# A change to a kernel

A Trainium2 kernel in Tile. Each change is traced through the code before it is run; then its result is given, and at the end why.

## The inputs

From the reference program:

~~~python
D_MODEL = 1024
BATCH = 1
SEQ = 2048
DEPTH = 1
CHUNK = 64
D_MLSTM = D_MODEL // 2
D_POOL = D_MODEL - D_MLSTM
N_HEADS = 4
HEAD_DIM = D_MLSTM // N_HEADS
CONV_WIDTH = 4
POOL_WINDOWS = (2, 4, 8, 16)
N_POOL_GROUPS = len(POOL_WINDOWS)
POOL_GROUP_DIM = D_POOL // N_POOL_GROUPS
N_EXPERT_GROUPS = 4
EXPERTS_PER_GROUP = 8
N_EXPERTS = N_EXPERT_GROUPS * EXPERTS_PER_GROUP
TOP_K = 2
D_EXPERT = D_MODEL // 2
MOE_BLOCK = 128
EPS = 1e-6
COL_U = 0
COL_V = COL_U + D_MLSTM
COL_O = COL_V + D_MLSTM
COL_I = COL_O + D_MLSTM
COL_F = COL_I + N_HEADS
COL_P = COL_F + N_HEADS
IN_COLS = COL_P + D_POOL
kernel_name = "hybrid_mlstm_pool_hmoe_block"
_drawn_inputs = setup_inputs
def setup_inputs(seed: int = 0) -> dict:
    key = jax.random.key(seed)
    ks = jax.random.split(key, 28)
    L = DEPTH
    def nrm(k, shape, scale):
        return jax.random.normal(k, shape, jnp.float32) * scale
    return {
        'x': nrm(ks[0], (BATCH, SEQ, D_MODEL), 1.0),
        'c': nrm(ks[1], (BATCH, D_MODEL), 1.0),
        'ada_w': nrm(ks[2], (L, D_MODEL, 6 * D_MODEL), D_MODEL ** -0.5),
        'ada_b': nrm(ks[3], (L, 6 * D_MODEL), 0.02),
        'norm1_g': 1.0 + nrm(ks[4], (L, D_MODEL), 0.02),
        'w_in': nrm(ks[5], (L, D_MODEL, IN_COLS), D_MODEL ** -0.5),
        'conv_w': nrm(ks[6], (L, CONV_WIDTH, D_MLSTM), CONV_WIDTH ** -0.5),
        'conv_b': nrm(ks[7], (L, D_MLSTM), 0.02),
        'w_q': nrm(ks[8], (L, N_HEADS, HEAD_DIM, HEAD_DIM), HEAD_DIM ** -0.5),
        'w_k': nrm(ks[9], (L, N_HEADS, HEAD_DIM, HEAD_DIM), HEAD_DIM ** -0.5),
        'b_igate': nrm(ks[10], (L, N_HEADS), 0.1),
        'b_fgate': jnp.linspace(3.0, 6.0, N_HEADS, dtype=jnp.float32)[None, :] + nrm(ks[11], (L, N_HEADS), 0.1),
        'mlstm_norm_g': 1.0 + nrm(ks[12], (L, D_MLSTM), 0.02),
        'mlstm_skip': 1.0 + nrm(ks[13], (L, D_MLSTM), 0.1),
        'w_pool': nrm(ks[14], (L, N_POOL_GROUPS, POOL_GROUP_DIM, POOL_GROUP_DIM), POOL_GROUP_DIM ** -0.5),
        'b_pool': nrm(ks[15], (L, D_POOL), 0.02),
        'pool_scale': 1.0 + nrm(ks[16], (L, D_POOL), 0.1),
        'w_out': nrm(ks[17], (L, D_MODEL, D_MODEL), D_MODEL ** -0.5),
        'norm2_g': 1.0 + nrm(ks[18], (L, D_MODEL), 0.02),
        'w_router_group': nrm(ks[19], (L, D_MODEL, N_EXPERT_GROUPS), D_MODEL ** -0.5),
        'b_router_group': nrm(ks[20], (L, N_EXPERT_GROUPS), 0.01),
        'w_router_expert': nrm(ks[21], (L, D_MODEL, N_EXPERTS), D_MODEL ** -0.5),
        'b_router_expert': nrm(ks[22], (L, N_EXPERTS), 0.01),
        'w_expert_gate': nrm(ks[23], (L, N_EXPERTS, D_MODEL, D_EXPERT), D_MODEL ** -0.5),
        'w_expert_up': nrm(ks[24], (L, N_EXPERTS, D_MODEL, D_EXPERT), D_MODEL ** -0.5),
        'w_expert_down': nrm(ks[25], (L, N_EXPERTS, D_EXPERT, D_MODEL), D_EXPERT ** -0.5),
        'final_g': 1.0 + nrm(ks[26], (D_MODEL,), 0.02),
    }
def setup_inputs(seed=0):
    import zlib
    import numpy as np
    out = dict(_drawn_inputs(seed))
    spreads = {}
    factors = {'b_igate': 200.0,
     'mlstm_norm_g': 3.791,
     'b_pool': 3.513,
     'b_router_group': 14.089,
     'b_router_expert': 15.047,
     'final_g': 21.64,
     'norm2_g': 2.682}
    for name, (base, spread) in spreads.items():
        noise = np.random.default_rng([zlib.crc32(name.encode()), seed]).standard_normal(out[name].shape)
        drawn = base * np.exp(spread * noise) if base else spread * noise
        out[name] = jnp.asarray(drawn.astype(out[name].dtype))
    for name, factor in factors.items():
        out[name] = (out[name] * factor).astype(out[name].dtype)
    return out
~~~

## The kernel

This version passes the check below. Parts that the changes do not touch are left out, as marked.

~~~python
from contextlib import ExitStack
import concourse.bass as bass
import concourse.tile as tile
from concourse import mybir
from concourse.bass import ds
from concourse._compat import with_exitstack
F32 = mybir.dt.float32
F32R = mybir.dt.float32r
BF16 = mybir.dt.bfloat16
I32 = mybir.dt.int32
AF = mybir.ActivationFunctionType
OP = mybir.AluOpType
# ... lines 13 to 15 left out
P = 128
T = 2048
D = 1024
# ... lines 19 to 22 left out
NE = 32
# ... lines 24 to 30 left out
CAP = T
# ... lines 32 to 35 left out
NB = 3
SF = 2
SR = P // 2
# ... lines 39 to 41 left out
def row_ap(ap, n, parts=P):
    return bass.AP(tensor=ap.tensor, offset=ap.offset, ap=[[0, parts], [1, n]])
@with_exitstack
def body(ctx, tc, x, c, ada_w, ada_b, norm1_g, w_in, conv_w, conv_b, w_q, w_k, b_igate, b_fgate,
         mlstm_norm_g, mlstm_skip, w_pool, b_pool, pool_scale, w_out, norm2_g, w_rg, b_rg, w_re, b_re,
         w_eg, w_eu, w_ed, final_g, out):
    nc = tc.nc
    V, S, G, PE, SP = nc.vector, nc.scalar, nc.gpsimd, nc.tensor, nc.sync
# ... lines 50 to 54 left out
    table = dram.tile([NE * CAP, 2], F32, name="table")
    const = ctx.enter_context(tc.tile_pool(name="const", bufs=1))
# ... lines 57 to 63 left out
    G.iota(base_e, pattern=[[CAP, NE]], base=0, channel_multiplier=0, allow_small_or_imprecise_dtypes=True)
    carry = const.tile([P, NE], F32, name="carry")
    V.memset(carry, 0.0)
    slots = const.tile([P, NB, 2, NE], F32, name="slots")
    gts = [slots[:, b, 1, :] for b in range(NB)]
    gix = [const.tile([P, NE], I32, name=f"gix{b}") for b in range(NB)]
    six = [const.tile([P, NE], I32, name=f"six{b}") for b in range(NB)]
    lim = const.tile([P, NE], F32, name="lim")
    pay_l = const.tile([P, 2, 2, 2], F32, name="pay_l")
    si_l = const.tile([P, 2, 2], I32, name="si_l")
    place = const.tile([NE, NB, NE], F32, name="place")
# ... lines 75 to 82 stand in the diff
            G.iota(place[:, b, at], pattern=[[step, n]], base=first_rank, channel_multiplier=0,
                   allow_small_or_imprecise_dtypes=True)
    def full_at(q):
        return rank_at[q] < N_FULL
    def half_at(q):
        return N_FULL <= rank_at[q] < N_FULL + N_HALF
    def open_at(q):
        return q != NE - 1 and (rank_at[q] < OPEN_HALF or N_FULL + N_HALF <= rank_at[q] < OPEN_NONE or q < SF)
    ecol = const.tile([P, 1], F32, name="ecol")
    G.iota(ecol, pattern=[[0, 1]], base=0, channel_multiplier=1, allow_small_or_imprecise_dtypes=True)
    def indices(b, cols, pin=lambda i: i):
        tok = slots[:, b, 0, cols]
        pin(V.tensor_scalar(gix[b][:, cols], tok, float(T - 1), None, op0=OP.min))
# ... lines 96 to 99 left out
    cnts = const.tile([P, NE], F32, name="cnts")
    last_scatter = []
    def rsqrt(pool, v, shape, name, pin=lambda i: i):
# ... lines 103 to 105 left out
        for _ in range(3):
# ... lines 107 to 114 left out
    with ExitStack() as actx:
# ... lines 116 to 132 left out
        first(SP.dma_start(cc, c.rearrange("b (p j) -> p (b j)", p=P)))
# ... lines 134 to 147 left out
        def ada_sum(six, a, slow=False):
            for j in range(KT):
                w = wk.tile([P, D], F32, name="adaw", tag="x1", bufs=NT)
                first(SP.dma_start(w, aw[:, j, six * D:(six + 1) * D]))
# ... lines 152 to 171 left out
        def ada_row(six, dst, g, slow=False):
            yield from ada_sum(six, dst, slow)
            for _ in range(6 if slow else 0):
                yield
            for hf in range(2):
                s = slice(hf * 512, hf * 512 + 512)
                b = wk.tile([P, 512], F32, name="adab", tag="xrh", bufs=3)
                SP.dma_start(b, row_ap(ada_b[0, six * D + hf * 512:six * D + hf * 512 + 512], 512))
# ... lines 180 to 182 left out
                if g is not None:
                    gr = wk.tile([P, 512], F32, name="adag", tag="z", bufs=1)
                    SP.dma_start(gr, row_ap(g[hf * 512:hf * 512 + 512], 512))
                    V.scalar_tensor_tensor(dst[:, s], dst[:, s], 1.0, gr, op0=OP.add, op1=OP.mult)
                yield
        def ada_rest():
# ... lines 189 to 192 left out
            SP.dma_start(modd[0:1, :], A2[0:1, :])
            yield from ada_row(3, B2, None, True)
            SP.dma_start(modd[1:2, :], B2[0:1, :])
            gate_f = wk.tile([P, D], F32, name="gate_f", tag="h2T", bufs=1)
            yield from ada_row(5, gate_f, None, True)
            SP.dma_start(gfd, gate_f[0:1, :])
            yield
        xqs = {}
        def load_x(ch):
            if ch >= NC:
                return
            for t in range(NT):
                xq = wk.tile([P, D], F32, name="xq", bufs=NT)
                r = (ch * NT + t) * P
                first(SP.dma_start(xq, x2[r:r + P, :]))
# ... lines 208 to 217 left out
        hhs = [hx.tile([P, KT // 2, CH], F32R, name="hh", tag="h", bufs=4) for _ in range(2)]
        hls = [hx.tile([P, KT // 2, CH], F32R, name="hl", tag="h", bufs=4) for _ in range(2)]
# ... lines 220 to 226 left out
        def unit_list(ch):
# ... lines 228 to 234 left out
            for _ in groups(ch):
# ... lines 236 to 240 left out
        def fetch(spec):
            kind, g, kh = spec
            ks = slice(kh * HK, (kh + 1) * HK)
            if kind == "w":
                raw = hx.tile([P, 2, 512], F32, name="wraw", tag=f"wraw{pos[0] % 2}")
                SP.dma_start(raw, w_out[0, kh * 2 * P:(kh + 1) * 2 * P, g * 512:g * 512 + 512]
                             .rearrange("(i p) n -> p i n", p=P))
            else:
# ... lines 249 to 251 left out
                first(SP.dma_start(raw[:, :, 0:256], wi[:, ks, c0:c0 + 256]))
                if w == 264:
                    G.tensor_copy(raw[:, :, 256:264], wif[:, ks, :])
            raw_q.append((raw, spec[0] == "w" and pos[0] >= len(specs) - 16 and pos[0] % 2 == 1))
        def prepare():
# ... lines 257 to 261 left out
            unit_q.append((hi, lo))
# ... lines 263 to 286 left out
        def in_v(ch, vh, ifc):
            w = 264 if vh == 0 else 256
            pb = [big([P, w]) for _ in range(NT)]
# ... lines 290 to 302 left out
        def in_w(evac):
            pb = [big([P, CH]) for _ in range(2)]
# ... lines 305 to 323 left out
        def out_w(ch, hf, tiles, ss, need_y):
            cs = slice(hf * 512, hf * 512 + 512)
            t0, nt = tiles[0], len(tiles)
            tk = slice(t0 * P, (t0 + nt) * P)
            pb = [big([P, 512]) for _ in tiles]
            for n, kk in enumerate((2, 3, 0, 1)):
# ... lines 330 to 333 left out
                for i in range(2):
# ... lines 335 to 339 left out
                    ys.append((yh, yl))
# ... lines 341 to 350 left out
            for t in tiles:
                r = (ch * NT + t) * P
                xr = wk.tile([P, 512], F32, name="xrh", bufs=3)
                SP.dma_start(xr, x2[r:r + P, cs])
# ... lines 355 to 359 left out
                if hf:
                    SP.dma_start(acc[r:r + P, :], x1)
# ... lines 362 to 364 left out
        def make_hT(ch):
# ... lines 366 to 388 left out
            for j in range(KT):
# ... lines 390 to 396 left out
                else:
                    hf = uc[:, j, :] if j < NH else pt[:, j - NH, HALO:HALO + CH]
                    first(S.activation(hf, p_, AF.Copy, scale=A1[:, j:j + 1]))
                    hfs.append(hf)
# ... lines 401 to 463 left out
        def mlstm(ch, res):
            late = None
            for t in range(NT):
# ... lines 467 to 530 left out
                late = mlstm_end(t, cols, nus, den, ssq)
# ... lines 532 to 646 left out
        def route(ch, lg, tiles):
# ... lines 648 to 706 left out
            def scatter():
                for t in range(nt):
                    for i in range(2):
                        st = G.indirect_dma_start(out=table[:, :], out_offset=bass.IndirectOffsetOnAxis(
                            ap=si[:, i, t:t + 1], axis=0), in_=pay[:, t, i, :], in_offset=None)
                        for q in scats:
                            tc.declare_no_dep(st.ins, q.ins, reason="each slot has one assignment")
                        scats.append(st)
                    yield
            yield
            if last:
                last_scatter.append(scatter())
            else:
                yield from scatter()
        def table_slots():
            tab = table.rearrange("(e b p) k -> b e (p k)", b=CAP // P, p=P)
            tb = wk.tile([NB * SF, 2 * P], F32, name="tb", tag="t2k", bufs=2)
            for b in range(NB):
                SP.dma_start(tb[b * SF:(b + 1) * SF, :], tab[b][0:SF])
            yield
            for _ in range(6):
                yield
            tp = sm([P, 2, NB * SF])
            for i in range(2):
                PE.transpose(tp[:, i, :], tb[:, i::2], ident[:NB * SF, :NB * SF])
            V.tensor_copy(slots[:, :, :, 0:SF], tp.rearrange("p v (b e) -> p b v e", b=NB))
            yield
        sums = []
        def to_slots(oh, rank, pay, nt, last):
            n = 2 * nt
            rk = rank.rearrange("p i t -> p (i t)")
            ov = wk.tile([P, 2, nt, 2, SF], F32, name="ov", tag="bcs", bufs=2)
            for i in range(2):
                V.scalar_tensor_tensor(ov[:, i, :, 0, :], bc(pay[:, :, i, 0:1], [P, nt, SF]), -2.0 * T,
                                       oh[:, i, :, 0:SF], op0=OP.add, op1=OP.mult)
                V.tensor_tensor(ov[:, i, :, 1, :], bc(pay[:, :, i, 1:2], [P, nt, SF]), oh[:, i, :, 0:SF], op=OP.mult)
            of = ov.rearrange("p i t v e -> p (i t) (v e)")
            po = sm([P, NB, 2, SF])
            for b in range(NB):
                rb = rk
                if b:
                    rb = small.tile([P, n], F32, name="rb", bufs=2)
                    V.tensor_scalar(rb, rk, -float(b * P), None, op0=OP.add)
# ... lines 750 to 754 left out
                if last:
                    V.tensor_tensor(slots[:, b, :, 0:SF], po[:, b], slots[:, b, :, 0:SF], op=OP.add)
                    indices(b, slice(0, SF))
            if not last:
                sums.append(po)
# ... lines 760 to 780 left out
        def dense(gen, every=1):
            n = 0
            for _ in gen:
# ... lines 784 to 790 left out
        for _ in range(KT):
            next(a1)
        for _ in range(3):
            next(b1)
        for _ in a1:
            pass
        for _ in range(KT):
            next(h0)
        for _ in range(KT - 3):
# ... lines 800 to 802 left out
        first(SP.dma_start(wif, wi[:, :, COL_I:COL_I + 8]))
# ... lines 804 to 806 left out
        for _ in b1:
            pass
        for _ in range(HK):
            next(h0)
        ahead(2)
        for _ in h0:
            pass
        wp_s = ca.tile([P, NH, DH], F32, name="wp_s")
        wqk = []
        for w in (w_q, w_k):
            t_ = wk.tile([P, NH, DH], F32, name="wqk", tag="t2k", bufs=2)
            first(S.dma_start(t_, w[0].rearrange("h d e -> d h e")))
            wqk.append(t_)
        first(S.dma_start(wp_s, w_pool[0].rearrange("h d e -> d h e")))
        wqk_t = []
        for w in wqk:
# ... lines 823 to 827 left out
            wqk_t.append(t_)
# ... lines 829 to 843 left out
        first(V.tensor_tensor(bps, bp, pscl, op=OP.mult))
# ... lines 845 to 852 left out
        first(S.dma_start(br[:, 0:4], row_ap(b_rg, 4)))
        first(S.dma_start(br[:, 4:36], row_ap(b_re, 32)))
# ... lines 855 to 859 left out
        G.affine_select(upper, upper, pattern=[[1, P]], compare_op=OP.is_gt, fill=0.0, base=0, channel_multiplier=-1)
# ... lines 861 to 872 left out
        for g, w in enumerate(WINDOWS):
            for t in range(w - 1):
                V.memset(wcor[:, g, t:t + 1], float(w) / (t + 1))
# ... lines 876 to 879 left out
        for q in range(NE * CAP // (P * P)):
            first(S.dma_start(tabf[q], fill))
        ss2 = None
        for ch in range(NC):
            if ch:
                load_x(ch + 1)
            if ch == 0:
                ada = ada_rest()
                side.append(ada)
            else:
                side.append(second(ch - 1, ss2, range(NT)))
                if ch == NC - 1:
                    side.append(table_slots())
# ... lines 893 to 927 left out
            def need_y():
                finish(ml)
                if not done:
                    for _ in y_mul():
                        pass
                    done.append(1)
            done = []
            for tiles in groups(ch):
# ... lines 936 to 939 left out
                if ch == NC - 1:
                    side.append(second(ch, ss2, tiles))
            finish(*side)
        V.tensor_copy(cnt_i, carry)
    lst = const.tile([1, 2 * NE + 1], I32, name="llist")
    def late_blocks(lp):
        nb = lp.tile([1, NE], F32, name="lnb")
        inc = lp.tile([1, NE], F32, name="linc")
        one = lp.tile([1, NE], F32, name="lone")
        jj = lp.tile([1, NE], F32, name="ljj")
        le = lp.tile([1, NE, NE], F32, name="lle")
# ... lines 951 to 957 stand in the diff
                if half_at(q) == half_at(r[0]) and full_at(q) == full_at(r[0]) and (len(r) == 1 or q - r[-1] == r[1] - r[0]):
                    r.append(q)
                    break
            else:
                runs.append([q])
        runs = [(r, slice(r[0], r[-1] + 1, r[1] - r[0] if len(r) > 1 else 1)) for r in runs]
        keep(V.memset(nb, 0.0))
        yield
        keep(V.memset(one, 1.0))
        yield
        for b in range(1, CAP // P):
            for r, at in runs if b < NB else [(None, slice(0, NE))]:
                if r and b == 1 and full_at(r[0]):
                    continue
                least = P + SR if r and b == 1 and half_at(r[0]) else b * P
                keep(V.scalar_tensor_tensor(nb[:, at], cnts[0:1, at], float(least), nb[:, at], op0=OP.is_gt, op1=OP.add))
# ... lines 974 to 979 stand in the diff
        yield
        keep(V.tensor_reduce(ej, le, axis=AX.X, op=OP.add))
        yield
        keep(V.tensor_scalar(ej, ej, float(NE - 1), None, op0=OP.min))
        yield
        keep(V.memset(one, float(NB)))
        yield
# ... lines 987 to 992 stand in the diff
        yield
        keep(V.tensor_scalar(bj, jj, one[:, 0:1], None, op0=OP.add))
        yield
        keep(V.tensor_tensor(le, le, bc(nb[:, None, :], [1, NE, NE]), op=OP.mult))
        yield
        keep(V.tensor_reduce(jj, le, axis=AX.X, op=OP.add))
        yield
        keep(V.tensor_tensor(bj, bj, jj, op=OP.subtract))
        yield
        keep(V.tensor_scalar(bj, bj, 0.0, float(CAP // P - 1), op0=OP.max, op1=OP.min))
        yield
        keep(V.tensor_copy(lst[:, 0:NE], ej))
# ... lines 1005 to 1007 left out
        keep(V.tensor_copy(lst[:, 2 * NE:2 * NE + 1], inc[:, NE - 1:NE]))
        yield
    with ExitStack() as mctx:
        cm = mctx.enter_context(tc.tile_pool(name="cm", reuse_waits="tile", bufs=1))
        wb = mctx.enter_context(tc.tile_pool(name="wb", reuse_waits="tile", bufs=2))
        ps = mctx.enter_context(tc.tile_pool(name="psm", reuse_waits="tile", bufs=2, space=PSUM))
        late = late_blocks(cm)
# ... lines 1015 to 1018 left out
        cnt_p = cm.tile([1, NE], I32, name="cnt_p")
        def load(e):
            if e >= NE:
                return
            if e < SF:
                eg, eu, ed = egw[e], euw[e], edw[e]
            else:
                q = nc.values_load(ids[0:1, e:e + 1], engines=(mybir.EngineType.SP,), min_val=0, max_val=NE - 1)
                eg, eu = (a[ds(q, 1)].rearrange("a p j n -> (a p) j n") for a in (egw, euw))
                ed = edw[ds(q, 1)].rearrange("a p s n -> (a p) s n")
            for m, src in enumerate((eg, eu)):
                for h in range(2):
                    raw = hx.tile([P, 4, 512], F32, name="eraw", tag="h", bufs=4)
                    loads.append(SP.dma_start(raw, src[:, h * 4:h * 4 + 4, :]))
                    raws[e, m, 2 * h], raws[e, m, 2 * h + 1] = raw[:, 0:2, :], raw[:, 2:4, :]
            for q in range(4):
                raw = hx.tile([P, 1, D], F32, name="eraw", tag="whi" if q < 2 else "wlo", bufs=2)
                loads.append(SP.dma_start(raw, ed[:, q:q + 1, :]))
                raws[e, 2, q] = raw
        keep = tc.keep_in_program_order
        on_pool = ((1, 1), (2, 1), (2, 3))
        def split_w(e, m, qs=range(4)):
# ... lines 1041 to 1043 left out
            for q in qs:
                bufs = 2 if m == 0 and q < 2 else 1
                hi = wb.tile([P, n, w], F32R, name="ehi", tag=f"ehi{m}{q}", bufs=bufs)
                lo = wb.tile([P, n, w], F32R, name="elo", tag=f"elo{m}{q}", bufs=bufs)
# ... lines 1048 to 1058 left out
        def gather_further(e):
            if e < NE and full_at(e):
                gather(e, 1)
            elif e < NE and half_at(e):
                gather(e, 1, SR)
        def x_t(e, b):
            xg = xgs[e, b]
            n = "" if b == 0 else "i"
            xh = wb.tile([P, KT, P], F32R, name="xh" + n, bufs=1)
            xl = wb.tile([P, KT, P], F32R, name="xl" + n, bufs=1)
            for q in range(2):
                p_ = ps.tile([P, 4, P], F32, name="pxt", tag="pxt", bufs=2)
                for j in range(4):
                    PE.transpose(p_[:, j, :], xg[:, q * 4 + j::KT], ident)
                s = slice(q * 4, q * 4 + 4)
                keep(S.activation(xh[:, s, :], p_, AF.Copy))
                keep(V.tensor_tensor(xl[:, s, :], p_, xh[:, s, :].bitcast(F32), op=OP.subtract))
            return xh, xl
# ... lines 1077 to 1080 left out
        class Block:
            def __init__(self, e, b, x):
                self.e, self.b, (self.xh, self.xl) = e, b, x
                self.pg = ps.tile([P, DE], F32, name="pg", bufs=1)
                self.a = wb.tile([P, DE], F32, name="act", bufs=1)
                self.ah = wb.tile([P, 4, P], F32R, name="ah", bufs=1)
                self.al = wb.tile([P, 4, P], F32R, name="al", bufs=1)
                self.pus, self.py, self.y = {}, {}, None
            def gate(self, k0=0, k1=KT):
                for k in range(k0, k1):
                    hi, lo = units[self.e, 0, k // 2]
                    mm3(self.pg, self.xh[:, k, :], self.xl[:, k, :], hi[:, k % 2, :], lo[:, k % 2, :], k == 0, k == KT - 1)
            def silu(self):
                keep(S.activation(self.a, self.pg, AF.Silu))
            def up(self, h, k0=0, k1=KT):
                if k0 == 0:
                    self.pus[h] = ps.tile([P, 256], F32, name="pu", bufs=2)
                cs = slice(h * 256, h * 256 + 256)
                for k in range(k0, k1):
                    hi, lo = units[self.e, 1, k // 2]
                    mm3(self.pus[h], self.xh[:, k, :], self.xl[:, k, :], hi[:, k % 2, cs], lo[:, k % 2, cs], k == 0,
                        k == KT - 1)
            def gated(self, h):
                cs = slice(h * 256, h * 256 + 256)
                keep(V.tensor_tensor(self.a[:, cs], self.a[:, cs], self.pus[h], op=OP.mult))
            def turn(self, h):
                p_ = ps.tile([P, 2, P], F32, name="pat", bufs=1)
                for j in range(2):
                    PE.transpose(p_[:, j, :], self.a[:, (2 * h + j) * P:(2 * h + j + 1) * P], ident)
                s = slice(2 * h, 2 * h + 2)
                keep(S.activation(self.ah[:, s, :], p_, AF.Copy))
                keep(V.tensor_tensor(self.al[:, s, :], p_, self.ah[:, s, :].bitcast(F32), op=OP.subtract))
            def down(self, k, hf):
                if hf not in self.py:
                    self.py[hf] = ps.tile([P, 512], F32, name=f"py{hf}", bufs=1)
                hi, lo = units[self.e, 2, k]
                cs = slice(hf * 512, hf * 512 + 512)
# ... lines 1118 to 1124 stand in the diff
            def add(self):
                keep(G.indirect_dma_start(out=acc[:, :], in_=self.y, in_offset=None, bounds_check=T - 1, oob_is_err=False,
                                          out_offset=bass.IndirectOffsetOnAxis(ap=six[self.b][:, self.e:self.e + 1], axis=0),
                                          compute_op=OP.add))
        class Half:
            def __init__(self, e, b, at, within):
                self.e, self.b, self.at, self.within = e, b, at, within
                self.xs = wb.tile([P, KT, P], F32R, name="xs", tag="xhi", bufs=1)
                self.y = wb.tile([SR, D], F32, name="ys", tag="xli", bufs=1)
                self.a = self.y[:, 512:1024]
                self.pus, self.py, self.as_ = {}, {}, None
            def turn_x(self, i):
                p_ = ps.tile([P, 4, SR], F32, name="pxs", tag="pxt", bufs=2)
                for j in range(4):
                    PE.transpose(p_[:, j, :], xgs[self.e, self.b][0:SR, i * 4 + j::KT], ident[0:SR, 0:SR])
                s = slice(i * 4, i * 4 + 4)
                keep(S.activation(self.xs[:, s, 0:SR], p_, AF.Copy))
                keep(V.tensor_tensor(self.xs[:, s, SR:P], p_, self.xs[:, s, 0:SR].bitcast(F32), op=OP.subtract))
# ... lines 1143 to 1145 left out
            def added(self, out_, p_):
                keep(S.activation(out_, p_[SR:P, :], AF.Copy))
                keep(V.tensor_tensor(out_, p_[0:SR, :], out_, op=OP.add))
# ... lines 1149 to 1153 left out
            def silu(self):
                for h in range(2):
                    cs = slice(h * 256, h * 256 + 256)
                    self.added(self.a[:, cs], self.pg[:, cs])
                for h in range(2):
                    cs = slice(h * 256, h * 256 + 256)
                    keep(S.activation(self.a[:, cs], self.a[:, cs], AF.Silu))
            def up(self, h, k0=0, k1=KT):
                if k0 == 0:
                    self.pus[h] = ps.tile([P, 256], F32, name="pu", bufs=2)
                cs = slice(h * 256, h * 256 + 256)
# ... lines 1165 to 1167 left out
            def gated(self, h):
                cs = slice(h * 256, h * 256 + 256)
# ... lines 1170 to 1172 left out
            def turn(self, h):
                if self.as_ is None:
                    self.as_ = wb.tile([P, 4, P], F32R, name="ahl", tag="ah", bufs=1) if self.within else \
                        hx.tile([P, 4, P], F32R, name="ahl", tag="wraw1")
                p_ = ps.tile([P, 2, SR], F32, name="pas", tag="pat", bufs=1)
                for j in range(2):
                    PE.transpose(p_[:, j, :], self.a[:, (2 * h + j) * P:(2 * h + j + 1) * P], ident[0:SR, 0:SR])
                s = slice(2 * h, 2 * h + 2)
                keep(S.activation(self.as_[:, s, 0:SR], p_, AF.Copy))
                keep(V.tensor_tensor(self.as_[:, s, SR:P], p_, self.as_[:, s, 0:SR].bitcast(F32), op=OP.subtract))
            def down(self, k, hf):
# ... lines 1184 to 1186 left out
                cs = slice(hf * 512, hf * 512 + 512)
                self.mm2(self.py[hf], self.as_[:, k, :], hi[:, 0, cs], lo[:, 0, cs], k == 0, k == 3)
            def weigh(self, hf):
                cs = slice(hf * 512, hf * 512 + 512)
                self.added(self.y[:, cs], self.py[hf])
                keep(V.scalar_tensor_tensor(self.y[:, cs], self.y[:, cs], gts[self.b][0:SR, self.e:self.e + 1],
                                            gate_f[0:SR, cs], op0=OP.mult, op1=OP.mult))
            def add(self):
                keep(G.indirect_dma_start(out=acc[:, :], in_=self.y, in_offset=None, bounds_check=T - 1, oob_is_err=False,
                                          out_offset=bass.IndirectOffsetOnAxis(ap=self.at[0:SR, self.e:self.e + 1], axis=0),
                                          compute_op=OP.add))
        def core(e, b, x, after=lambda m: None):
            A = Block(e, b, x)
            A.gate()
            A.silu()
            after("silu")
            A.up(0)
            A.gated(0)
            after("up0")
            A.up(1, 0, KT // 2)
            A.turn(0)
            A.up(1, KT // 2, KT)
            A.gated(1)
            after("up1")
            for hf in range(2):
                A.down(0, hf)
            A.turn(1)
            after("turn")
            for hf in range(2):
                A.down(1, hf)
            after("down")
            for k in (2, 3):
                for hf in range(2):
# ... lines 1220 to 1226 stand in the diff
            for i in range(2):
                H.turn_x(i)
            H.gate()
            H.silu()
            H.up(0)
            H.gated(0)
            H.up(1, 0, KT // 2)
            H.turn(0)
            H.up(1, KT // 2, KT)
            H.gated(1)
            H.down(0, 0)
            H.down(0, 1)
            H.down(1, 0)
            H.turn(1)
            H.down(1, 1)
            for hf in range(2):
# ... lines 1243 to 1249 stand in the diff
            A.gate(0, KT // 2)
            for i in range(2):
                H.turn_x(i)
            after("gate")
            A.gate(KT // 2, KT)
            A.silu()
            H.gate()
            after("silu")
            A.up(0)
            A.gated(0)
            H.silu()
            A.up(1, 0, KT // 2)
            A.turn(0)
            A.up(1, KT // 2, KT)
            A.gated(1)
            after("up0")
            H.up(0, 0, KT // 2)
            A.turn(1)
            H.up(0, KT // 2, KT)
            H.gated(0)
            H.up(1)
            H.gated(1)
            after("up1")
            for k in range(4):
                A.down(k, 0)
            H.turn(0)
            A.weigh(0)
            after("turn")
            for k in range(2):
                A.down(k, 1)
            H.turn(1)
            for k in (2, 3):
                A.down(k, 1)
            A.weigh(1)
            A.add()
            after("down")
            for hf in range(2):
                for k in range(4):
                    H.down(k, hf)
                H.weigh(hf)
            H.add()
        dyn = slice(SF, NE)
        of_order = {}
        def rank():
            t_ = wb.tile([NE, 4 + NB, NE], F32, name="key", tag="xli", bufs=1)
            key, eye, gt, col, pl = t_[:, 0, :], t_[:, 1, :], t_[:, 2, :], t_[:, 3, :], t_[:, 4:, :]
            cb = wb.tile([NE, P], F32, name="cntb", tag="xhi", bufs=1)
            one = ident[0:NE, 0:NE]
            keep(V.scalar_tensor_tensor(key, carry[0:NE, :], float(NE * T), base_e[0:NE, :], op0=OP.mult, op1=OP.subtract))
            keep(V.tensor_scalar(key[:, 0:SF], base_e[0:NE, 0:SF], -1.0, -float(NE * T), op0=OP.mult, op1=OP.add))
            keep(V.tensor_tensor(eye, key, one, op=OP.mult))
            keep(V.tensor_reduce(col[:, 0:1], eye, axis=AX.X, op=OP.add))
            keep(V.tensor_scalar(gt, key, col[:, 0:1], None, op0=OP.is_gt))
            keep(V.tensor_reduce(col[:, 1:2], gt, axis=AX.X, op=OP.add))
            keep(V.tensor_scalar(pl, place, col[:, 1:2], None, op0=OP.is_equal))
            keep(V.tensor_tensor(eye, carry[0:NE, :], one, op=OP.mult))
# ... lines 1306 to 1308 left out
        def ranked():
# ... lines 1310 to 1313 left out
            PE.matmul(p_[0:NB * NE, 1, 0:1], pl.rearrange("e b q -> e (b q)"), ecol[0:NE, :], start=True, stop=True)
            of_order["pat"] = p_
        def placed():
            p_ = of_order["pat"]
            keep(V.tensor_copy(ids, p_[0:1, 0, NE:2 * NE]))
            keep(V.tensor_copy(cnt_p, p_[0:1, 0, 0:NE]))
            keep(V.tensor_copy(cnts, p_[:, 0, 0:NE]))
            for b in range(NB):
                r = slice(b * NE, (b + 1) * NE)
                keep(V.tensor_scalar(trow[r, :], p_[r, 1, 0:1], float(CAP // P), float(b), op0=OP.mult, op1=OP.add))
        trow = cm.tile([NB * NE, 1], I32, name="trow")
        def fetch_slots():
            tb = hx.tile([NB * NE, 2 * P], F32, name="tb", tag="wraw0")
# ... lines 1327 to 1329 left out
        def turn_slots():
            tb = of_order["tb"]
            tp = ps.tile([P, 2, NB * NE], F32, name="ptb", tag="pat", bufs=1)
            for i in range(2):
                PE.transpose(tp[:, i, :], tb[:, i::2], ident[:NB * NE, :NB * NE])
            of_order["tp"] = tp
        def place_slots():
            tp = of_order["tp"].rearrange("p v (b e) -> p b v e", b=NB)
            keep(V.tensor_copy(slots[:, :, :, dyn], tp[:, :, :, dyn]))
            indices(0, dyn, keep)
        six_h = cm.tile([P, NE], I32, name="six_h")
        def place_further():
            for b in range(1, NB):
                indices(b, dyn, keep)
            keep(V.tensor_scalar(lim[:, dyn], cnts[:, dyn], float(P + SR), 2.0 * T, op0=OP.is_gt, op1=OP.mult))
            keep(V.tensor_tensor(six_h[:, dyn], lim[:, dyn], slots[:, 1, 0, dyn], op=OP.add))
        fg, rows_ = [], []
        def fetch_rows(t_):
            r = len(rows_) * P
            SP.dma_start(t_, acc[r:r + P, :])
            rows_.append(t_)
        def squares(xs):
            ss = cm.tile([P, len(xs)], F32, name="ssf", bufs=2)
            for i, x_ in enumerate(xs):
                jf = hx.tile([P, D], BF16, name="jf", tag="wraw0")
                keep(S.activation(jf, x_, AF.Square, accum_out=ss[:, i:i + 1]))
            return ss
        def roots(ss, n, name="rsf"):
            keep(V.tensor_scalar(ss, ss, 1.0 / D, EPS, op0=OP.mult, op1=OP.add))
            return rsqrt(cm, ss, [P, n], name, keep)
        def scaled(x_, rs, i, eng=V):
            if eng is not V:
                keep(S.activation(x_, x_, AF.Copy, scale=rs[:, i:i + 1]))
                keep(eng.tensor_tensor(x_, x_, fg[0], op=OP.mult))
                return
            keep(V.scalar_tensor_tensor(x_, x_, rs[:, i:i + 1], fg[0], op0=OP.mult, op1=OP.mult))
        def norm_squares(i):
            sums_of[i] = squares(rows_[i:i + 4])
        def norm_roots(i):
            roots_of[i] = roots(sums_of[i], 4, f"rsf{i // 4 % 2}")
        def norm_rows(*tiles, eng=V):
            for j in tiles:
                scaled(rows_[j], roots_of[j // 4 * 4], j % 4, eng)
# ... lines 1373 to 1381 stand in the diff
            q = NE - 1
            return keep(G.indirect_dma_start(out=o2, out_offset=bass.IndirectOffsetOnAxis(ap=six[b][:, q:q + 1], axis=0),
# ... lines 1384 to 1393 stand in the diff
                for _ in range(4):
                    t_ = hx.tile([P, 2, D], F32, name="xf", tag="h", bufs=4)
                    for i in range(2):
                        fetch_rows(t_[:, i, :])
            elif (b, m) == (0, "up1"):
                for tag in ("whi", "wlo"):
# ... lines 1400 to 1405 stand in the diff
            elif (b, m) == (0, "end"):
                norm_roots(0)
                norm_rows(0, 1, 2, 3)
                norm_squares(4)
            elif (b, m) == (1, "silu"):
                norm_squares(8)
            elif (b, m) == (1, "up0"):
                norm_roots(4)
                norm_rows(4)
            elif (b, m) == (1, "up1"):
                norm_rows(5)
            elif (b, m) == (1, "turn"):
                norm_rows(6, 7)
                norm_squares(12)
            elif (b, m) == (1, "down"):
                norm_roots(8)
                norm_rows(9, 11, eng=G)
                norm_rows(8, 10)
        load(0)
        gate_f = cm.tile([P, D], F32, name="gate_f")
        SP.dma_start(gate_f, bass.AP(tensor=gfd.tensor, offset=gfd.offset, ap=[[0, P], [1, D]]))
        gather(0, 0)
        split_w(0, 0, (0, 1))
        x0 = x_t(0, 0)
        gather(1, 0)
        for _ in last_scatter[0]:
            pass
        for e in range(NE):
            if e == 1:
                turn_slots()
                place_slots()
                gather(SF, 0)
            split_w(e, 0, (2, 3))
            if e < SF:
                gather(e, 1)
            elif not open_at(e):
# ... lines 1442 to 1446 left out
            def own(m, e=e):
                if m == "gate":
                    split_w(e, 1, (1, 0, 2, 3))
                elif m == "silu":
# ... lines 1451 to 1454 left out
                    split_w(e, 2, (3,))
            def following(m, e=e, nxt=nxt):
                if m == "up1":
                    split_w(e + 1, 0, (0,))
                elif m == "turn":
                    if e == 0:
                        placed()
                    if e + 1 < NE:
# ... lines 1463 to 1469 stand in the diff
                if e == 0:
# ... lines 1471 to 1476 stand in the diff
                own(m)
                following(m)
            def order_first(m):
                if m == "silu":
                    rank()
                elif m == "up1":
                    ranked()
                elif m == "down":
                    fetch_slots()
            if full_at(e):
                x1 = []
                def first_then(m, own=own, e=e, x1=x1):
# ... lines 1489 to 1495 stand in the diff
                last_y[:] = [core(e, 0, x0, first_then)]
                if e == NE - 1:
                    last_hook(0, "end")
                last_y.append(core(e, 1, x1[0], following))
            elif half_at(e):
                joint_core(e, x0, both)
            else:
                core(e, 0, x0, both)
            if open_at(e):
                with ExitStack() as after_loads:
                    after_loads.enter_context(tc.issue_after(loads[-1].ins))
                    lds, (cnt,) = nc.values_load_multi_w_load_instructions(
                        (cnt_i if e < SF else cnt_p)[0:1, e:e + 1], min_val=0, max_val=CAP, bass_reorder=False)
                for i in lds:
                    if i.ins.engine != mybir.EngineType.SP:
                        keep(i)
                def third(e=e):
                    if not full_at(e):
                        gather(e, 2)
                    with tc.If(cnt > 2 * P + SR) as more:
                        core(e, 2, x_t(e, 2))
                    with more.Else():
                        half_core(e, 2)
                def second_and_third(e=e):
                    core(e, 1, x_t(e, 1))
                    with tc.If(cnt > 2 * P):
                        third()
                if full_at(e):
                    with tc.If(cnt > 2 * P):
                        third()
                elif half_at(e):
                    with tc.If(cnt > P + SR):
                        gather(e, 1)
                        second_and_third()
                else:
                    with tc.If(cnt > P):
                        if e >= SF:
                            gather(e, 1)
                        with tc.If(cnt > P + SR) as more:
                            second_and_third()
                        with more.Else():
                            half_core(e, 1)
            if e >= SF and open_at(e):
                gather_further(e + 1)
            x0 = nxt[0] if nxt else None
# ... lines 1541 to 1553 stand in the diff
            pass
    n_late = nc.values_load(lst[0:1, 2 * NE:2 * NE + 1], min_val=0, max_val=NE)
    with tc.If(n_late > 0):
        with ExitStack() as lctx:
            lb = lctx.enter_context(tc.tile_pool(name="lb", bufs=1))
            lw = lctx.enter_context(tc.tile_pool(name="lw", bufs=2))
            ps = lctx.enter_context(tc.tile_pool(name="psl", bufs=1, space=PSUM))
            gate_l = lb.tile([P, D], F32, name="gate_l")
            SP.dma_start(gate_l, bass.AP(tensor=gfd.tensor, offset=gfd.offset, ap=[[0, P], [1, D]]))
# ... lines 1563 to 1565 left out
            tbl = table.rearrange("(e b p) k -> (e b) p k", b=CAP // P, p=P)
            with tc.For_i(0, n_late, 1) as j:
                qv = nc.values_load(lst[0:1, ds(j, 1)], engines=(mybir.EngineType.SP,), min_val=0, max_val=NE - 1)
                ev = nc.values_load(ids[0:1, ds(qv, 1)], engines=(mybir.EngineType.SP,), min_val=0, max_val=NE - 1)
                bv = nc.values_load(lst[0:1, ds(j + NE, 1)], engines=(mybir.EngineType.SP,), min_val=0,
                                    max_val=CAP // P - 1)
                sl = lb.tile([P, 2], F32, name="lsl")
                SP.dma_start(sl, tbl[ds(ev * (CAP // P) + bv, 1)].rearrange("a p k -> (a p) k"))
# ... lines 1574 to 1577 left out
                V.tensor_scalar(tf, sl[:, 0:1], float(T - 1), None, op0=OP.min)
# ... lines 1579 to 1582 left out
                xh = lb.tile([P, KT, P], F32R, name="lxh")
                xl = lb.tile([P, KT, P], F32R, name="lxl")
                for q in range(2):
# ... lines 1586 to 1588 left out
                    s = slice(q * 4, q * 4 + 4)
                    S.activation(xh[:, s, :], p_, AF.Copy)
                    V.tensor_tensor(xl[:, s, :], p_, xh[:, s, :].bitcast(F32), op=OP.subtract)
                def part(src, k, n):
                    raw = lw.tile([P, 1, 512], F32, name="lraw")
                    SP.dma_start(raw, src[ds(ev, 1), :, k * 512:(k + 1) * 512].rearrange("a p n -> p a n"))
# ... lines 1595 to 1599 left out
                for m, src in enumerate((wgr, wur)):
                    for k in range(KT):
                        hi, lo = part(src, k, 512)
                        PE.matmul(pgu[m], xh[:, k, :], hi, start=k == 0, stop=False)
                        PE.matmul(pgu[m], xh[:, k, :], lo, start=False, stop=False)
                        PE.matmul(pgu[m], xl[:, k, :], hi, start=False, stop=k == KT - 1)
# ... lines 1606 to 1616 left out
                for hf in range(2):
                    cs = slice(hf * 512, hf * 512 + 512)
# ... lines 1619 to 1628 left out
        with ExitStack() as fctx:
            fp = fctx.enter_context(tc.tile_pool(name="fp", reuse_waits="tile", bufs=3))
            fg = fp.tile([P, D], F32, name="fg", bufs=1)
            S.dma_start(fg, row_ap(final_g, D))
            for t0 in range(0, T // P, 2):
                n = 2
                xt_ = fp.tile([P, n, D], F32, name="xf", bufs=4)
                SP.dma_start(xt_, acc[t0 * P:(t0 + n) * P, :].rearrange("(a p) d -> p a d", p=P))
# ... lines 1637 to 1642 left out
                for i in range(n):
                    V.scalar_tensor_tensor(xt_[:, i, :], xt_[:, i, :], rs[:, i:i + 1], fg, op0=OP.mult, op1=OP.mult)
                S.dma_start(o2[t0 * P:(t0 + n) * P, :].rearrange("(a p) d -> p a d", p=P), xt_)
_INS = ['x', 'c', 'ada_w', 'ada_b', 'norm1_g', 'w_in', 'conv_w', 'conv_b', 'w_q', 'w_k', 'b_igate', 'b_fgate',
        'mlstm_norm_g', 'mlstm_skip', 'w_pool', 'b_pool', 'pool_scale', 'w_out', 'norm2_g', 'w_router_group',
        'b_router_group', 'w_router_expert', 'b_router_expert', 'w_expert_gate', 'w_expert_up', 'w_expert_down',
        'final_g']
_OUTS = [((1, 2048, 1024), 'float32')]
def kernel(**inputs):
# ... lines 1652 to 1658 left out
    for name in _INS:
        a = _np.ascontiguousarray(inputs[name])
        arrays[f"in_{name}_dram"] = a
        args.append(nc.dram_tensor(f"in_{name}_dram", a.shape, _mybir.dt.from_np(a.dtype), kind="ExternalInput").ap())
    for i, (shape, dtype) in enumerate(_OUTS):
        dt = _mybir.dt.from_np(_np.dtype(dtype))
        args.append(nc.dram_tensor(f"out_{i}_dram", shape, dt, kind="ExternalOutput").ap())
# ... lines 1666 to 1669 left out
~~~

## The check

Each version is built for the chip and then run in the instruction-level simulator with its race detector on. The run must end, and the outputs must be finite and agree with the reference within bounds. A version can fail by a data race, a semaphore race, a deadlock, NaN or inf, wrong values, a read of memory that it has not written, or a refusal by the build. The simulator fills memory that was never written with NaN and refuses most reads of bytes that still belong to an earlier tile. Tile gives a tile its slot at its first write; tiles of one tag take their slots in the order in which the code first writes them, while other ready work may be reordered; a deadlock over slots is found when the kernel is built.

## Change 1, to the kernel above

~~~diff
--- before.py
+++ after.py
@@ -75,8 +75,7 @@
     n_dyn = NE - SF
     rank_at = [n_dyn + i for i in range(SF)] + [0] * n_dyn
     for at, n, first_rank, step in ((slice(0, SF), SF, n_dyn, 1), (slice(SF, NE, 2), n_dyn // 2, n_dyn // 2, 1),
-                                    (slice(SF + 1, SF + 14, 4), 4, 0, 1), (slice(SF + 17, NE - 1, 4), 3, 5, 1),
-                                    (slice(NE - 1, NE), 1, 4, 1),
+                                    (slice(SF + 1, NE - 1, 4), (n_dyn + 2) // 4 - 1, 1, 1), (slice(NE - 1, NE), 1, 0, 1),
                                     (slice(SF + 3, NE, 4), n_dyn // 4, n_dyn // 2 - 1, -1)):
         rank_at[at] = [first_rank + step * i for i in range(n)]
         for b in range(NB):
@@ -951,7 +950,7 @@
         ej = lp.tile([1, NE], F32, name="lej")
         bj = lp.tile([1, NE], F32, name="lbj")
         keep = tc.keep_in_program_order
-        shut = [q for q in range(NE) if not open_at(q)]
+        shut = [q for q in range(NE - 1) if not open_at(q)]
         runs = []
         for q in shut:
             for r in runs:
@@ -974,6 +973,14 @@
                 yield
         keep(V.tensor_tensor_scan(inc, one, nb, 0.0, op0=OP.mult, op1=OP.add))
         yield
+        end, before = slice(NE - 1, NE), slice(NE - 2, NE - 1)
+        keep(V.tensor_scalar(ej[:, 0:1], inc[:, end], 0.0, None, op0=OP.is_gt))
+        yield
+        for b in range(NB):
+            keep(V.scalar_tensor_tensor(nb[:, end], cnts[0:1, end], float(b * P), nb[:, end], op0=OP.is_gt, op1=OP.add))
+            yield
+        keep(V.scalar_tensor_tensor(inc[:, end], nb[:, end], ej[:, 0:1], inc[:, before], op0=OP.mult, op1=OP.add))
+        yield
         keep(V.tensor_scalar(jj, base_e[0:1, :], 1.0 / CAP, None, op0=OP.mult))
         yield
         keep(V.tensor_tensor(le, bc(inc[:, None, :], [1, NE, NE]), bc(jj[:, :, None], [1, NE, NE]), op=OP.is_le))
@@ -987,6 +994,8 @@
         for r, at in runs:
             keep(V.memset(one[:, at], 2.0 if full_at(r[0]) else 1.0))
             yield
+        keep(V.memset(one[:, end], 0.0))
+        yield
         keep(V.tensor_tensor(nb, nb, one, op=OP.add))
         yield
         keep(V.tensor_tensor(nb[:, 0:NE - 1], nb[:, 0:NE - 1], one[:, 1:NE], op=OP.subtract))
@@ -1118,7 +1127,7 @@
                 mm3(self.py[hf], self.ah[:, k, :], self.al[:, k, :], hi[:, 0, cs], lo[:, 0, cs], k == 0, k == 3)
             def weigh(self, hf):
                 if self.y is None:
-                    self.y = wb.tile([P, D], F32, name="y", tag="xhi" if self.e == NE - 1 and self.b else "y", bufs=1)
+                    self.y = wb.tile([P, D], F32, name="y", bufs=1)
                 cs = slice(hf * 512, hf * 512 + 512)
                 keep(V.scalar_tensor_tensor(self.y[:, cs], self.py[hf], gts[self.b][:, self.e:self.e + 1], gate_f[:, cs],
                                             op0=OP.mult, op1=OP.mult))
@@ -1220,7 +1229,8 @@
                     A.down(k, hf)
             for hf in range(2):
                 A.weigh(hf)
-            A.add()
+            if e < NE - 1:
+                A.add()
             return A.y
         def half_core(e, b):
             H = Half(e, b, six[b], True)
@@ -1243,7 +1253,9 @@
                 for k in (2, 3):
                     H.down(k, hf)
                 H.weigh(hf)
-            H.add()
+            if e < NE - 1:
+                H.add()
+            return H.y
         def joint_core(e, x, after):
             A = Block(e, 0, x)
             H = Half(e, 1, six_h, False)
@@ -1373,9 +1385,12 @@
                 SP.dma_start(o2[j * P:(j + 1) * P, :], rows_[j])
         sums_of, roots_of = {}, {}
         again, last_y = {}, []
+        def room_again(b):
+            tag, n = (("xh", 1), ("xl", 1), ("ehi00", 2))[b]
+            again[b] = wb.tile([P, D], F32, name="xa", tag=tag, bufs=n)
         def fetch_again(b):
             q = NE - 1
-            x_ = again[b] = wb.tile([P, D], F32, name="xa", tag=("xh", "xl")[b], bufs=1)
+            x_ = again[b]
             keep(G.indirect_dma_start(out=x_, out_offset=None, in_=acc[:, :], bounds_check=T - 1, oob_is_err=False,
                                       in_offset=bass.IndirectOffsetOnAxis(ap=gix[b][:, q:q + 1], axis=0)))
         def store_again(b):
@@ -1384,10 +1399,6 @@
                                              in_=again[b], in_offset=None, bounds_check=T - 1, oob_is_err=False))
         def last_hook(b, m):
             if (b, m) == (0, "silu"):
-                for _ in late:
-                    pass
-                fg.append(cm.tile([P, D], F32, name="fg", tag="lle"))
-                SP.dma_start(fg[0], row_ap(final_g, D))
                 for q in range(2):
                     for part in ("ehi", "elo"):
                         fetch_rows(wb.tile([P, D], F32, name="xf", tag=f"{part}0{q}", bufs=2))
@@ -1400,6 +1411,7 @@
                     for _ in range(2):
                         fetch_rows(hx.tile([P, D], F32, name="xf", tag=tag, bufs=2))
                 for i in range(2):
+                    room_again(i)
                     fetch_again(i)
             elif (b, m) == (0, "down"):
                 norm_squares(0)
@@ -1463,7 +1475,7 @@
                         nxt.append(x_t(e + 1, 0))
                     if e + 2 != SF:
                         gather(e + 2, 0)
-                    if e:
+                    for _ in range(2 if e else 0):
                         next(late, None)
                 elif m == "down":
                     split_w(e + 1, 0, (1,))
@@ -1471,6 +1483,11 @@
                     order_first(m)
                 elif e == 1 and m == "up0":
                     place_further()
+                if e == NE - 4 and m == "silu":
+                    for _ in late:
+                        pass
+                    fg.append(cm.tile([P, D], F32, name="fg", tag="lle"))
+                    SP.dma_start(fg[0], row_ap(final_g, D))
                 if e == NE - 1:
                     last_hook(1, m)
             def both(m, own=own, following=following):
@@ -1489,7 +1506,7 @@
                     own(m)
                     if m == "turn":
                         x1.append(x_t(e, 1))
-                    if m == "down" and open_at(e):
+                    if m == "down":
                         gather(e, 2)
                     if e == NE - 1:
                         last_hook(0, m)
@@ -1541,13 +1558,29 @@
         norm_roots(12)
         norm_rows(13, 15, eng=G)
         norm_rows(12)
+        norm_rows(14)
         for i in range(2):
             keep(V.tensor_tensor(again[i], again[i], last_y[i], op=OP.add))
         ss = squares([again[i] for i in range(2)])
-        norm_rows(14)
         rs = roots(ss, 2, "rsa")
         for i in range(2):
             scaled(again[i], rs, i)
+        room_again(2)
+        lds, (cnt,) = nc.values_load_multi_w_load_instructions(cnt_p[0:1, NE - 1:NE], min_val=0, max_val=CAP,
+                                                               bass_reorder=False)
+        for i in lds:
+            if i.ins.engine != mybir.EngineType.SP:
+                keep(i)
+        with tc.If(cnt > 2 * P):
+            fetch_again(2)
+            with tc.If(cnt > 2 * P + SR) as more:
+                y = core(NE - 1, 2, x_t(NE - 1, 2))
+                keep(V.tensor_tensor(again[2], again[2], y, op=OP.add))
+            with more.Else():
+                y = half_core(NE - 1, 2)
+                keep(V.tensor_tensor(again[2][0:SR], again[2][0:SR], y, op=OP.add))
+            scaled(again[2], roots(squares([again[2]]), 1, "rsc"), 0)
+            store_again(2)
         stored = [store_again(b) for b in range(2)]
         tc.declare_no_dep(stored[1].ins, stored[0].ins, reason="an expert has a token once")
         for _ in late:
~~~

### Trace

1. The hunks in order.
 - Ranks: `rank_at`/`place` re-dealt; expert 31 gets rank 0.
 - `shut` loses expert 31.
 - After the scan, `ej[:, 0:1]` holds a flag, and `nb[end]` and `inc[end]` are recomputed.
 - `one[end]` is set to 0.
 - `Block.weigh`: `y` always takes tag "y", `bufs=1`; "xhi" for expert 31's later blocks is gone.
 - `core` and `half_core` skip the add for expert 31; `half_core` returns `H.y`.
 - `room_again(b)` is split from `fetch_again`, with tags xh, xl, ehi00.
 - The `late` drain and `fg` load move from expert 31 to expert 28 at "silu"; two `late` steps are taken per turn.
 - `gather(e, 2)` becomes unconditional in `first_then`.
 - The tail moves `norm_rows(14)` up and adds an If that runs block 2 of expert 31.

2. Ranks. `n_dyn` is 30. `slice(2,32,2)` has 15 places, ranks 15 to 29. `slice(3,31,4)` is 3, 7, ..., 27, with `(30+2)//4-1 = 7` places, ranks 1 to 7. Place 31 has rank 0. `slice(5,32,4)` is 5, ..., 29, 7 places, ranks 14 down to 8. Every rank 0 to 29 occurs once, so the permutation holds. Expert 31 was rank 4 and full in the passing code, since `last_y` has two entries read there; rank 0 is therefore full too.

3. Late list. With expert 31 out of `runs`, `nb[end]` starts with only the blocks b >= 3. Is `inc[end] > 0` the right flag? The scan at index 31 is the sum of all late blocks, so yes. Then b = 0, 1, 2 add counts over 0, 128 and 256, making `nb[end]` the full block count. `inc[end] = nb[end]*flag + inc[30]` gives 0 when nothing is late. This pays for the dropped `A.add()`: the late pass re-reads all of `acc`, so expert 31 must then be added from block 0.

4. Block index. For expert e, the sum over earlier experts of `nb + one - one_next` is `inc[e-1] + one[0] - one[e]`, so `bj = j - inc[e-1] + one[e]`. With `one[31] = 0` expert 31 begins at block 0, and others keep 1 or 3. `ej[:, 0:1]` is written before it is read as a scalar, and is overwritten only later by the reduce. All operands are SBUF on partition 0. This closes.

5. `y` slots. The new line is `self.y = wb.tile([P, D], F32, name="y", bufs=1)`. Expert 31 is full, so the loop runs `last_y[:] = [core(e, 0, x0, first_then)]`, then `last_hook(0, "end")`, then `last_y.append(core(e, 1, x1[0], following))`. Each `core` makes a Block with its own `y`. Do both need the one "y" slot at the same time?
 - Expert 31, block 0: `A.weigh(0)` first writes y0, which takes the slot.
 - `A.add()` is skipped, and `core` returns y0.
 - `last_hook(0, "end")` is `norm_roots(0)`, `norm_rows(0, 1, 2, 3)`, `norm_squares(4)`; none of them reads y0.
 - Block 1: `A.weigh(0)` first writes y1, same tag, one buffer.
 - The next reader of y0 is in the tail: `keep(V.tensor_tensor(again[i], again[i], last_y[i], op=OP.add))` with i = 0, after the loop.
 So y0 cannot be released until that add, and y1 cannot be written until y0 is released.

6. Can the add of y0 run before block 1's weigh? The weigh is `keep(V.scalar_tensor_tensor(self.y[:, cs], ...))` and the add is `keep(V.tensor_tensor(...))`. Both are on the Vector engine and both are held by `tc.keep_in_program_order`, with the weigh first in the code. The weigh waits for the slot, the slot waits for the add, and the add waits for the weigh. For i = 1 the add also reads y1 itself. The cycle is closed.

7. Does an earlier expert behave differently, making the single slot look sound? For e < 31, `A.add()` is y's last reader and precedes the next block's weigh. `last_y` keeps a handle there, but its tail read is only of expert 31's tiles, since `last_y[:]` is reset at each full expert. The old expression sent expert 31's block 1 to "xhi" exactly where two tiles live together. No printed line takes over that separation: `Half` names its tile "ys" in "xli", and `room_again` uses xh, xl and ehi00.

8. Could the result be a stale read instead of a stall? A slot goes back only after all accessors of its tile, and the tail add is a recorded accessor of y0. y1 does not overwrite y0; its write waits. The build's slot allocation meets the cycle before any simulated instruction.

9. Block 2 in the tail. `x_t(NE-1, 2)` uses xhi/xli, which block 1 is done with; `again[0]` and `again[1]` sit in xh and xl. Block 2's y would want "y" too, but both adds precede it there. `again[2]` takes a slot of ehi00: one holds `units[31, 0, 0]`, read again by block 2's gate, the other a row tile whose store has been issued by then, so a slot comes free once that store has completed. `gather(e, 2)` at "down" writes `xgs[31, 2]` before the If. `half_core` yields SR rows, matched by `again[2][0:SR]`.

10. Order in DRAM. `norm_rows(14)` now precedes the scatter of block 2, so the whole-row stores to `o2` come earlier in the code than the overwriting scatters. The gather for `again[2]` reads `acc` after the other experts' adds, and expert 31 no longer adds. Nothing worse appears here.

11. `late` and `fg`. At expert 28 `late` is drained and `fg` then takes tag "lle"; `le`'s last reader is within the drained generator. The row norms that use `fg[0]` start at expert 31. This closes.

12. Weighing: the list arithmetic, the ranks and the tail If hold on the printed lines. The fault met first is the "y" slot: two tiles of expert 31 need one buffer, with y0's last reader held behind y1's first write on the Vector engine. It does not depend on data or schedule. The forecast is that the build finds a deadlock over slots.

Verdict before the run: it deadlocks (chance of passing: 5 in 100).

### Result

The version deadlocked.

~~~text
DeadlockException: Deadlock detected!
Tile y_22265 (needed by I-22266, InstTensorScalarPtr from kernel.py::1132) is waiting for a slot of tag 'y' (without tag= or offset=, a tile's tag is its name) of pool 'wb' (bufs=1); all of that tag's slots are held by y_22053.
If the tiles on a line above must be live at the same time, raise bufs= for their tag or give some of them another tag.
  line 1699, in kernel: with _tile.TileContext(nc) as tc:
~~~

## Trying a fix

Steps 5 and 6 found this fault: y_22265 is the `y` of expert 31's block 1, y_22053 that of block 0, and I-22266 is the weigh at line 1132. The repair can give block 1 a slot outside tag 'y'; "xhi" is free by its weigh.

~~~diff
--- before.py
+++ after.py
@@ -1128,5 +1128,5 @@
             def weigh(self, hf):
                 if self.y is None:
-                    self.y = wb.tile([P, D], F32, name="y", bufs=1)
+                    self.y = wb.tile([P, D], F32, name="y", tag="xhi" if self.e == NE - 1 and self.b else "y", bufs=1)
                 cs = slice(hf * 512, hf * 512 + 512)
                 keep(V.scalar_tensor_tensor(self.y[:, cs], self.py[hf], gts[self.b][:, self.e:self.e + 1], gate_f[:, cs],
~~~

Block 1's `xh` is last read by its up matmuls, before the weigh writes `y` into "xhi", so both results can live until the tail adds. Block 2's `x_t` takes "xhi" only after the add of block 1, and its `y` follows its own matmuls. Both tiles fill 4096 bytes per partition, so no space is added. The main risk is a second fault in the new tail, such as the slot of `again[2]` or left-out gather lines. Chance of passing: 82 in 100.

The patched version passed the check.

The run confirms that a separate slot for block 1 ends the deadlock; the patched version was not run on a chip. Whether the inputs reached the tail If or the late pass is not shown. The patch cures the fault by taking back one line of the change; later blocks of expert 31 use "xhi" too. `bufs=2` on "y" would also separate the tiles, for 4096 more bytes per partition; whether there is room for them is not shown.

## Why change 1 failed

A slot comes free only after its holder's last accessor; the message shows the wait and the holder, while this is Tile's release rule. Before the change the "xhi" tag kept the two results of expert 31 apart, and the tail's read of the first result already came after the second result's first write in kept Vector order.

On a chip. The build stops while the instructions are being ordered, so no program exists and nothing reaches a chip.

The trace in hindsight. Steps 5 and 6 decided it, and step 7 named the lost separation correctly. The recount of step 2 gives ranks 0 to 29 once each, and step 4's offset for expert 31 is 0. Step 9's statement that the row tile's store has been issued holds on the printed lines: `rows_[0]` is the row tile in ehi00, and `norm_rows(0, 1, 2, 3)` at `(0, "end")` stores it by `SP.dma_start(o2[j * P:(j + 1) * P, :], rows_[j])`. The patched version keeps the rank, late-list and tail If code, so what steps 3, 4, 9 and 11 accepted did not fail the check there; whether the inputs take the tail If or the late pass is not shown.

To carry over. When a change puts two tiles that had separate tags onto one `bufs=1` tag, find the last accessor of the first tile, read or write, and check whether that access must wait for the second tile's first write, through a kept program order on one engine or through any other chain of waits. Here the tail's read of y0 was there before the change; only the tag that kept y1 away from it was lost.
